# A change to a kernel

A Trainium2 kernel in Tile. Each change is traced through the code before it is run; then its result is given, and at the end why.

## The inputs

From the reference program:

~~~python
D_MODEL = 1024
BATCH = 1
SEQ = 256
DEPTH = 2
N_HEADS_ATTN = 8
HEAD_DIM = 64
N_KV_GROUPS = 2
HEADS_PER_GROUP = N_HEADS_ATTN // N_KV_GROUPS
D_ATTN = N_HEADS_ATTN * HEAD_DIM
D_KV = N_KV_GROUPS * HEAD_DIM
D_CONV = D_MODEL - D_ATTN
CONV_WIDTH = 3
CMP_BLOCK = 32
CMP_STRIDE = 16
CMP_OVERLAP = CMP_BLOCK // CMP_STRIDE
CMP_HIDDEN = 256
SEL_BLOCK = 64
SEL_RATIO = SEL_BLOCK // CMP_STRIDE
N_SELECT = 16
WINDOW = 512
Q_BLOCK = 128
ROPE_THETA = 500000.0
ROPE_DIM = HEAD_DIM // 4
D_FF = 2816
N_GATES = 3 * N_HEADS_ATTN
D_IN_PROJ = D_ATTN + 6 * D_KV + N_GATES + 3 * D_CONV
EPS = 1e-6
NEG_INF = -1e30
FORCE_SCORE = 1e9
MAX_POS_OFFSET = 1024
SCALE = 1.0 / math.sqrt(HEAD_DIM)
DEPTH_2 = 1
GRID_W = 64
CTX_LEN = 256
N_MOD = 6
F_GROUPS = 8
F_GROUP_DIM = 128
F_WIDTH = F_GROUPS * F_GROUP_DIM
D_INNER = 2 * D_MODEL
N_HEADS = D_INNER // HEAD_DIM
N_GROUPS = 4
HEADS_PER_GROUP_2 = N_HEADS // N_GROUPS
D_STATE = 128
BC_WIDTH = N_GROUPS * D_STATE
CONV_K = 5
CHUNK = 128
def setup_inputs(seed=0):
    out = dict(first_inputs(seed))
    for name, value in second_inputs(seed + 1).items():
        if name != "x":
            out[name + "_2"] = value
    return out
def setup_inputs(seed=0):
    import zlib
    import numpy as np
    out = dict(_drawn_inputs(seed))
    spreads = {}
    factors = {'cmp_pe_k': 8.0,
     'cmp_pe_v': 3.398,
     'ctx_2': 8.0,
     'c_ctx_2': 6.061,
     'b_mod_2': 3.707,
     'norm1_w_2': 7.136,
     'norm2_w_2': 3.548,
     'conv_b_2': 8.0,
     'd_skip_2': 64.0,
     'ssd_norm_w_2': 8.0,
     'b_router_2': 8.0,
     'b_gate_up_2': 8.0,
     'b_down_2': 42.027}
    for name, (base, spread) in spreads.items():
        noise = np.random.default_rng([zlib.crc32(name.encode()), seed]).standard_normal(out[name].shape)
        drawn = base * np.exp(spread * noise) if base else spread * noise
        out[name] = __import__('jax').numpy.asarray(drawn.astype(out[name].dtype))
    for name, factor in factors.items():
        out[name] = (out[name] * factor).astype(out[name].dtype)
    return out
~~~

## The kernel

This version passes the check below. Parts that the changes do not touch are left out, as marked.

~~~python
import math
import numpy as np
import concourse.bacc as bacc
import concourse.bass as bass
import concourse.tile as tile
from concourse import mybir
from concourse.bass_utils import run_bass_kernel_spmd
F32 = mybir.dt.float32
F32R = mybir.dt.float32r
I32 = mybir.dt.int32
U32 = mybir.dt.uint32
AF = mybir.ActivationFunctionType
OP = mybir.AluOpType
AX = mybir.AxisListType
PS = bass.MemoryType.PSUM
P = 128
D = 1024
KD = 8
NL = 2
FB = 11
CAP = 64
EB = 2
# ... lines 23 to 46 left out
    end = n * 16 + 31
# ... lines 48 to 149 left out
    for _ in g:
        pass
class Prog:
    def __init__(self, tc, A, out, stop=None, dbg=None):
        self.tc, self.nc, self.A, self.out = tc, tc.nc, A, out
# ... lines 155 to 157 left out
        self.xp, self.xraw, self.xspl = None, 0, 0
        self.dbg = dbg or {}
    def T(self, pool, shape, dt=F32, tag="t", bufs=None):
        self.n += 1
        kw = {} if bufs is None else {"bufs": bufs}
        return pool.tile(list(shape), dt, name=f"{tag}_{self.n}", tag=tag, **kw)
# ... lines 164 to 166 left out
    def mm(self):
        return self.T(self.ps, [P, 512], tag="A", bufs=4)
    def pb(self):
        return self.T(self.ps, [P, 512], tag="B", bufs=2)
    def tp(self):
        return self.T(self.ps, [P, 512], tag="T", bufs=2)
    def c(self, name):
        lo, hi = CST[name]
        return self.cst[:, lo:hi]
    def b4(self, shape, dt=F32):
        return self.T(self.sp, shape, dt, tag="b4", bufs=self.nb["b4"])
    def b2(self, shape, dt=F32):
        return self.T(self.sp, shape, dt, tag="b2", bufs=self.nb["b2"])
    def b1(self, shape, dt=F32):
        return self.T(self.sp, shape, dt, tag="b1", bufs=self.nb["b1"])
    def bs(self, shape, dt=F32):
        if math.prod(shape[1:]) <= 32:
            return self.T(self.sp, shape, dt, tag="bt", bufs=24)
        return self.T(self.sp, shape, dt, tag="bs", bufs=self.nb["bs"])
# ... lines 186 to 205 left out
    def units(self, src, nk, n):
        per = max(d for d in range(1, nk + 1) if nk % d == 0 and d * n <= 2048)
        for i in range(nk // per):
            h, l = self.weights(src[:, i * per * n:(i + 1) * per * n])
            yield [(i * per + k, h[:, k * n:(k + 1) * n], l[:, k * n:(k + 1) * n]) for k in range(per)]
    def kw(self, src, nk, n):
        return [(h, l) for u in self.units(src, nk, n) for _, h, l in u]
    def proj2(self, src, xT, n, tmajor=False):
        xh, xl = xT
        ps = [self.pb() for _ in range(2)]
# ... lines 216 to 230 left out
        t.matmul(ps, xh, wh, start=start, stop=False)
        t.matmul(ps, xh, wl, start=False, stop=False)
        t.matmul(ps, xl, wh, start=False, stop=stop)
    def row(self, src, n=D):
        r = self.b4([P, n])
        self.nc.scalar.dma_start(r, bass.AP(tensor=src.tensor, offset=src.offset, ap=[[0, P], [1, n]]))
        return r
    def rstd(self, ss, n, mul=1.0):
        nc = self.nc
        ms = self.bs([P, 1])
        k = 1.0 / (mul * mul)
        nc.vector.tensor_scalar(ms, ss, k / n, k * EPS, op0=OP.mult, op1=OP.add)
        r = self.bs([P, 1])
        nc.gpsimd.tensor_tensor(r, ms, self.c("mhalf")[:, 0:1], op=OP.pow)
        return r
    def split_T(self, xn, nk, xh, xl):
        nc = self.nc
        for k0 in range(0, nk, 4):
            ps = self.tp()
            for k in range(k0, k0 + 4):
                nc.tensor.transpose(ps[:, (k - k0) * P:(k - k0 + 1) * P], xn[:, k * P:(k + 1) * P], self.c("ident"))
# ... lines 252 to 255 left out
    def split2(self, n4, shape):
        mk = self.b4 if n4 else self.b2
        return mk(shape, F32R), mk(shape, F32R)
    def rstd2(self, s2, n, mul=1.0):
        nc = self.nc
        k = 1.0 / (mul * mul)
        m0 = self.bs([P, 1])
        nc.vector.tensor_scalar(m0, s2[:, 0:1], k / n, k * EPS, op0=OP.mult, op1=OP.add)
        nc.vector.scalar_tensor_tensor(m0, s2[:, 1:2], k / n, m0, op0=OP.mult, op1=OP.add)
        r = self.bs([P, 1])
        nc.gpsimd.tensor_tensor(r, m0, self.c("mhalf")[:, 0:1], op=OP.pow)
        return r
# ... lines 268 to 270 left out
        return tuple(self.T(self.lp, [P, KD, 2, P], F32R, tag=n, bufs=1) for n in ("xTh", "xTl"))
    def norm_t(self, t, nrm):
        nc = self.nc
        grow, xh, xl = nrm
        s2 = self.bs([P, 2])
        xn = self.b4([P, D])
        for n in range(2):
            sl = slice(n * 512, n * 512 + 512)
            nc.scalar.activation(xn[:, sl], self.x[t][:, sl], AF.Square, accum_out=s2[:, n:n + 1])
        r = self.rstd2(s2, D)
        for n in range(2):
            sl = slice(n * 512, n * 512 + 512)
            nc.vector.scalar_tensor_tensor(xn[:, sl], self.x[t][:, sl], r, grow[:, sl], op0=OP.mult, op1=OP.mult)
            self.split_T(xn[:, sl], 4, xh[:, n * 4:n * 4 + 4, t], xl[:, n * 4:n * 4 + 4, t])
    def post(self, t, acc, grow, mul):
        nc = self.nc
        s2 = self.bs([P, 2])
        y = self.b4([P, D])
        j = self.b2([P, 512])
        for n in range(2):
            nc.scalar.activation(j, acc[n], AF.Square, accum_out=s2[:, n:n + 1])
            sl = slice(n * 512, n * 512 + 512)
            nc.vector.tensor_tensor(y[:, sl], acc[n], grow[:, sl], op=OP.mult)
        r = self.rstd2(s2, D, mul)
        for n in range(2):
            sl = slice(n * 512, n * 512 + 512)
            nc.vector.scalar_tensor_tensor(self.x[t][:, sl], y[:, sl], r, self.x[t][:, sl], op0=OP.mult, op1=OP.add)
    def down(self, acc, lhs, w, t, first, last):
        wh, wl = w
        for c in range(2):
            h, l = lhs(c, t)
            for n in range(2):
                sl = slice(c * D + n * 512, c * D + n * 512 + 512)
                self.mm3(acc[t][n], h, l, wh[:, sl], wl[:, sl], first and c == 0, last and c == 1)
    def rows_gemm(self, srcs, lhs, after):
        acc = [[self.mm() for _ in range(2)] for _ in range(2)]
        nu = len(srcs)
        lag = []
        for u, src in enumerate(srcs):
# ... lines 310 to 321 left out
    def ffn(self, l, f, nrm, after):
        nc, A = self.nc, self.A
        _, xh, xl = nrm
        gpost = self.row(A[f + "_post"][l])
        acc = [[self.mm() for _ in range(2)] for _ in range(2)]
        act = {}
        def lhs(j):
            hh, hl = act[j]
            return lambda c, t: (hh[:, (2 * c + t) * P:(2 * c + t + 1) * P], hl[:, (2 * c + t) * P:(2 * c + t + 1) * P])
        for j in range(FB):
# ... lines 332 to 338 left out
                    nc.tensor.transpose(tp[:, (2 * c + t) * P:(2 * c + t + 1) * P], s[:, c * P:(c + 1) * P], self.c("ident"))
            hh, hl = self.split2(False, [P, 512])
# ... lines 341 to 376 left out
        nc.scalar.activation(hs, ang, AF.Sin, scale=0.5)
# ... lines 378 to 391 left out
    def mixer(self, l, nrm, after, fill=None, nfill=0.0):
        nc, A = self.nc, self.A
        V, S, TE = nc.vector, nc.scalar, nc.tensor
        ident = self.c("ident")
        _, xh, xl = nrm
# ... lines 397 to 414 left out
        vt = []
# ... lines 416 to 445 left out
        ah, al = self.split2(True, [P, 4, 2, P])
# ... lines 447 to 449 left out
        def cmp_prep():
# ... lines 451 to 458 left out
            for kv in range(2):
                src = x2[:, kv]
# ... lines 461 to 483 left out
            hT = self.bs([P, 2, 2, 32])
# ... lines 485 to 504 left out
        def cmp_att(t):
            pc = self.mm()
# ... lines 507 to 568 left out
        def att_end(t):
            o = self.b2([P, 512])
            ss = self.bs([P, 1])
# ... lines 572 to 592 left out
        def conv():
            cw = self.bs([P, 4, 4])
            S.dma_start(cw, A["conv_wg"][l])
            yh, yl = self.split2(True, [P, 4, 256])
            ssc = self.bs([P, 2, 4])
            for c in range(4):
                w = self.kw(A["win_c"][l * 4 + c], KD, 384)
                pa, pb = self.pb(), self.pb()
# ... lines 601 to 627 left out
            for t in range(2):
                ss = self.bs([P, 1])
                V.tensor_reduce(ss, ssc[:, t], axis=AX.X, op=OP.add)
                r = self.rstd(ss, 512)
                o = self.b4([P, D])
                for n in range(2):
                    ps = self.pb()
                    for c in range(4):
                        sl = slice((c % 2) * D + n * 512, (c % 2) * D + n * 512 + 512)
                        self.mm3(ps, yh[:, c, t * P:(t + 1) * P], yl[:, c, t * P:(t + 1) * P],
                                 w[c // 2][0][:, sl], w[c // 2][1][:, sl], c == 0, c == 3)
                        yield 0.65
                    S.activation(o[:, n * 512:n * 512 + 512], ps, AF.Copy, scale=r)
                oc.append(o)
        def dense():
            if fill is not None:
# ... lines 644 to 646 left out
        gpost = self.row(A["mix_post"][l])
        w = [self.weights(A["wout"][l * 4 + q]) for q in range(2)]
        for t in range(2):
            acc = []
            for n in range(2):
                ps = self.mm()
                for c in range(4):
                    sl = slice((c % 2) * D + n * 512, (c % 2) * D + n * 512 + 512)
                    self.mm3(ps, ah[:, c, t], al[:, c, t], w[c // 2][0][:, sl], w[c // 2][1][:, sl], c == 0, c == 3)
                o = oc[t][:, n * 512:n * 512 + 512]
                V.tensor_tensor(o, o, ps, op=OP.add)
                acc.append(o)
            self.post(t, acc, gpost, 1.0)
            after(t)
    def mod_vectors(self):
        nc, A = self.nc, self.A
        V, S = nc.vector, nc.scalar
        cs = []
        for name in ("c", "c_ctx"):
            c = self.row(A[name])
            th = self.b4([P, D])
            S.activation(th, c, AF.Tanh, scale=0.5)
            V.scalar_tensor_tensor(c, th, 1.0, c, op0=OP.add, op1=OP.mult)
            V.tensor_scalar(c, c, 0.5, None, op0=OP.mult)
            cs.append(c)
        mv = self.T(self.cp, [P, 48], tag="modv")
# ... lines 673 to 676 left out
        for u in range(24):
            w = self.raw(A["w_mod"][u])
            for q in range(2):
                ch = u * 2 + q
                ww = w[:, q * D:(q + 1) * D]
                if ch < 16:
                    j = self.b4([P, D])
                    V.scalar_tensor_tensor(j, ww, 1.0, cs[1], op0=OP.mult, op1=OP.mult, accum_out=mc[:, ch:ch + 1])
                V.scalar_tensor_tensor(ww, ww, 1.0, cs[0], op0=OP.mult, op1=OP.mult, accum_out=mv[:, ch:ch + 1])
            yield 1
        V.tensor_tensor(mv, mv, bm, op=OP.add)
        V.tensor_tensor(mc, mc, bm[:, 0:16], op=OP.add)
        n1 = self.bs([P, 8])
        S.dma_start(n1, A["norm1"])
        self.a1 = self.T(self.cp, [P, 8], tag="a1")
        self.a1c = self.T(self.cp, [P, 8], tag="a1c")
# ... lines 693 to 698 stand in the diff
        s2 = self.bs([P, 2])
        y = self.b4([P, D])
        for n in range(2):
            sl = slice(n * 512, n * 512 + 512)
            nc.scalar.activation(y[:, sl], x[:, sl], AF.Square, accum_out=s2[:, n:n + 1])
        r = self.rstd2(s2, D)
        for n in range(2):
            sl = slice(n * 512, n * 512 + 512)
            nc.vector.tensor_scalar(y[:, sl], x[:, sl], r, None, op0=OP.mult)
            ps = self.tp()
            v = self.b2([P, 4, P])
            for i in range(4):
                k = n * 4 + i
                nc.tensor.transpose(ps[:, i * P:(i + 1) * P], y[:, k * P:(k + 1) * P], self.c("ident"))
# ... lines 713 to 715 left out
            nc.scalar.copy(h, v)
            nc.vector.tensor_tensor(xl[:, n * 4:n * 4 + 4, t], v, h.bitcast(F32), op=OP.subtract)
    def fm(self, w, X, m=P):
        TE = self.nc.tensor
        ps = self.pb()
        xh, xl = X
        for k in range(KD):
# ... lines 723 to 726 left out
            TE.matmul(ps[0:m, 0:256], wl, mh, start=False, stop=k == KD - 1)
        return ps
    def conv_silu(self, ps, ch, out):
        nc = self.nc
        cw = self.cw2[:, ch]
        acc = self.b1([P, 256])
        nc.scalar.activation(acc, ps[:, 0:256], AF.Identity, scale=cw[:, 2:3], bias=cw[:, 5:6])
        for k in (1, 3, 0, 4):
            d = k - 2
            o = slice(max(0, -d), 256 - max(0, d))
            i = slice(max(0, d), 256 - max(0, -d))
            nc.vector.scalar_tensor_tensor(acc[:, o], ps[:, i], cw[:, k:k + 1], acc[:, o], op0=OP.mult, op1=OP.add)
        th = self.b1([P, 256])
        nc.scalar.activation(th, acc, AF.Tanh)
        nc.vector.scalar_tensor_tensor(out, th, 1.0, acc, op0=OP.add, op1=OP.mult)
    def ssd_dt(self, X):
        nc, A = self.nc, self.A
        V, S, TE = nc.vector, nc.scalar, nc.tensor
        w = self.kw(A["win2_dt"], KD, 64)
        ps = self.fm(w, X, 64)
        z = self.b1([64, 256])
        V.tensor_scalar(z, ps[0:64, 0:256], self.dtc[0:64, 0:1], None, op0=OP.add)
        e = self.b1([64, 256])
        S.activation(e, z, AF.Abs)
        S.activation(e, e, AF.Exp, scale=-1.0)
        r = self.b1([64, 256])
        V.tensor_scalar(r, e, 2.0, None, op0=OP.add)
        V.reciprocal(r, r)
        V.tensor_tensor(r, e, r, op=OP.mult)
        r2 = self.b1([64, 256])
        V.tensor_tensor(r2, r, r, op=OP.mult)
        q = self.b1([64, 256])
# ... lines 759 to 762 left out
        V.tensor_tensor(q, q, r, op=OP.mult)
        V.scalar_tensor_tensor(q, z, 0.0, q, op0=OP.max, op1=OP.add)
        V.tensor_scalar(z, q, self.dtc[0:64, 1:2], None, op0=OP.mult)
        tp = self.tp()
        for i, src in enumerate((q, z)):
# ... lines 768 to 777 left out
                nc.tensor.transpose(tp[:, i * P:(i + 1) * P], f[:, t * P:(t + 1) * P], self.c("ident"))
# ... lines 779 to 804 left out
        nc, A = self.nc, self.A
        V, S = nc.vector, nc.scalar
# ... lines 807 to 821 left out
        V.tensor_tensor(wt, wt, dt, op=OP.mult)
        self.cX, self.cwt = X, wt
        yield 4
    def context(self, g):
        nc, A = self.nc, self.A
        V, S, TE = nc.vector, nc.scalar, nc.tensor
        X, wt = self.cX, self.cwt
        bt = self.b2([P, 2, 2, P])
        tp = None
        for d, ps in enumerate(self.chunks(A["win2_b"][g], X)):
# ... lines 832 to 841 left out
        for d in range(2):
            ps = self.pb()
            for t in range(2):
                xw = self.b2([P, 512])
# ... lines 846 to 852 left out
        nc, A = self.nc, self.A
        V, S = nc.vector, nc.scalar
# ... lines 855 to 869 left out
        S.dma_start(dsk, bass.AP(tensor=A["d_skip"].tensor, offset=A["d_skip"].offset, ap=[[0, P], [1, 32]]))
# ... lines 871 to 874 left out
    def ssd_feed(self, g, X, G):
        V, S, TE = self.nc.vector, self.nc.scalar, self.nc.tensor
        A = self.A
        ident = self.c("ident")
        G["BT"], G["CT"] = [], []
        tp = None
        for d, ps in enumerate(self.chunks(A["win2_b"][g], X)):
# ... lines 882 to 890 left out
        for d, ps in enumerate(self.chunks(A["win2_c"][g], X)):
# ... lines 892 to 898 left out
        V, S = self.nc.vector, self.nc.scalar
# ... lines 900 to 907 left out
    def ssd_core(self, g, G, ssz):
        nc, A = self.nc, self.A
        V, S, TE = nc.vector, nc.scalar, nc.tensor
        ident = self.c("ident")
# ... lines 912 to 926 left out
        for d in range(2):
            h0 = self.b2([P, 512])
            nc.sync.dma_start(h0, self.hctx[d, g])
            xw = self.b2([P, 512])
# ... lines 931 to 940 left out
        for t in range(2):
            yd = self.mm()
            ms = [[], []]
            for hf in range(2):
                ps = self.mm()
                for d in range(2):
                    hh = d * 32 + g * 8 + hf * 4
# ... lines 948 to 982 left out
    def ssd_out(self, g, G, o_ssd):
        nc, A = self.nc, self.A
        V, S, TE = nc.vector, nc.scalar, nc.tensor
        yh, yl = self.split2(True, [P, 4, 2, P])
        gw = self.sd["gw"]
        for c0 in (0, 2):
# ... lines 989 to 993 left out
            for c in (c0, c0 + 1):
                src = tp[:, (c - c0) * 256:(c - c0) * 256 + 256]
# ... lines 996 to 1002 left out
        for t in range(2):
            for n in range(2):
                ps = self.pb()
                for c in range(4):
                    sl = slice((c % 2) * D + n * 512, (c % 2) * D + n * 512 + 512)
# ... lines 1008 to 1014 left out
    def four_u(self, X, U):
        for n in range(2):
            ps = self.proj2(self.A["win2_f"][n], X, 512)
            for t in range(2):
                self.nc.scalar.copy(U[t][:, n * 512:n * 512 + 512], ps[t])
            yield 10.4
    def fourier(self, U, uh, ul):
        nc = self.nc
        V, S, TE = nc.vector, nc.scalar, nc.tensor
        dft = self.T(self.sp, [P, 1280], tag="dft", bufs=1)
        S.dma_start(dft, self.A["dft"])
        for g in range(8):
            ps = self.mm()
# ... lines 1028 to 1030 left out
            S.copy(a, ps)
            yield 1.7
            p2 = self.mm()
# ... lines 1034 to 1036 left out
            S.copy(h, p2[:, 0:256])
            V.tensor_tensor(ul[:, g].rearrange("p t n -> p (t n)"), p2[:, 0:256], h.bitcast(F32), op=OP.subtract)
            yield 0.9
    def gate_proj(self, name, X, dst):
        V, S = self.nc.vector, self.nc.scalar
        for n in range(2):
            ps = self.proj2(self.A[name][n], X, 512)
            for t in range(2):
                m = dst[t][:, n * 512:n * 512 + 512]
                S.activation(m, ps[t], AF.Tanh, scale=0.5)
                V.tensor_scalar(m, m, 0.5, 0.5, op0=OP.mult, op1=OP.add)
            yield 10.4
    def second(self, X):
        nc, A = self.nc, self.A
        V, S, TE = nc.vector, nc.scalar, nc.tensor
        ssz = self.T(self.yp, [P, 2, 4], tag="ssz", bufs=1)
        o_ssd = [self.T(self.yp, [P, D], tag="ossd", bufs=2) for _ in range(2)]
        U = [self.T(self.yp, [P, D], tag="U", bufs=2) for _ in range(2)]
        self.ssd_begin(X)
        Gs = [{} for _ in range(4)]
# ... lines 1057 to 1068 left out
    def tail2(self, X, ssz, o_ssd, U, G3, after):
        nc, A = self.nc, self.A
        V, S, TE = nc.vector, nc.scalar, nc.tensor
        uh, ul = (self.T(self.sp, [P, 8, 2, P], F32R, tag=n, bufs=1) for n in ("hch", "hcl"))
        gf = [self.b4([P, D]) for _ in range(2)]
        gs = [self.b4([P, D]) for _ in range(2)]
        def dense():
            yield from self.ssd_out(3, G3, o_ssd)
# ... lines 1077 to 1083 stand in the diff
            r = self.rstd(s2, 2048)
            V.scalar_tensor_tensor(gs[t], o_ssd[t], r, gs[t], op0=OP.mult, op1=OP.mult)
        mh, ml = self.xT()
        def mixed(t, acc):
            for n in range(2):
                sl = slice(n * 512, n * 512 + 512)
                m = gf[t][:, sl]
                V.tensor_tensor(m, m, acc[n], op=OP.mult)
                V.tensor_tensor(m, m, gs[t][:, sl], op=OP.add)
# ... lines 1093 to 1095 left out
        def done(t, acc):
            for n in range(2):
                sl = slice(n * 512, n * 512 + 512)
                tmp = self.b2([P, 512])
                V.tensor_tensor(tmp, acc[n], g1[:, sl], op=OP.mult)
                V.tensor_tensor(self.x[t][:, sl], self.x[t][:, sl], tmp, op=OP.add)
# ... lines 1102 to 1143 stand in the diff
            V.max_index(idx, top, lg)
            idf = self.bs([P, 8])
            V.tensor_copy(idf, idx)
            e4 = self.bs([P, 4])
            nm = self.bs([P, 1])
# ... lines 1149 to 1283 stand in the diff
        ident = self.c("ident")
        over = self.bs([P, 32])
        V.tensor_scalar(over, cnt, -float(CAP), 0.0, op0=OP.add, op1=OP.max)
        mx = self.bs([P, 1])
        V.tensor_reduce(mx, over, axis=AX.X, op=OP.max)
# ... lines 1289 to 1291 left out
        with tc.If(ovf > 0):
# ... lines 1293 to 1298 left out
            for t in range(2):
                V.scalar_tensor_tensor(wo[:, :, t], posm[t], float(CAP), Wt[t], op0=OP.is_ge, op1=OP.mult)
            nc.sync.dma_start(wd.rearrange("e p t -> p e t"), wo)
            hT = self.T(self.sp, [P, KD, 2, P], tag="xg", bufs=2)
            for t in range(2):
                y = self.b4([P, D])
                V.tensor_tensor(y, hh[t].bitcast(F32), hl[t].bitcast(F32), op=OP.add)
                for k0 in (0, 4):
                    tp = self.tp()
                    for k in range(k0, k0 + 4):
                        TE.transpose(tp[:, (k - k0) * P:(k - k0 + 1) * P], y[:, k * P:(k + 1) * P], ident)
                    V.tensor_copy(hT[:, k0:k0 + 4, t], tp.rearrange("p (k t) -> p k t", k=4))
            with tc.For_i(0, 32) as e:
# ... lines 1312 to 1314 left out
                with tc.If(ne > 0):
                    we = self.T(self.sp, [P, 2], tag="we", bufs=1)
                    nc.sync.dma_start(we, wd[bass.ds(e, 1)].rearrange("a p t -> p (a t)"))
                    aT = self.T(self.sp, [P, KD, 2, P], tag="xg", bufs=2)
                    vg, vu = self.b4([P, 2, 512]), self.b4([P, 2, 512])
                    va = {(gu, t): (vg, vu)[gu][:, t] for gu in range(2) for t in range(2)}
                    for nb in range(2):
                        for gu in range(2):
                            blk = gu * 2 + nb
                            bt = self.b2([P, 512])
                            src = A["b_gu_rows"][bass.ds(e, 1), blk * 512:blk * 512 + 512]
                            nc.sync.dma_start(bt, src.to_broadcast([P, 512]))
                            ps = [self.mm() for _ in range(2)]
                            for u in range(2):
                                raw = self.T(self.wp, [P, 2048], tag="raw", bufs=NRAW)
                                nc.sync.dma_start(raw, A["w_gu"].rearrange("(e b) p n -> e b p n", b=4)[bass.ds(e, 1), blk, :, u * 2048:u * 2048 + 2048]
                                                  .rearrange("a p n -> (a p) n"))
                                for t in range(2):
                                    for k in range(4):
                                        TE.matmul(ps[t], hT[:, u * 4 + k, t], raw[:, k * 512:k * 512 + 512],
                                                  start=u == 0 and k == 0, stop=u == 1 and k == 3)
                            for t in range(2):
                                V.tensor_tensor(va[gu, t], ps[t], bt, op=OP.add)
                        for t in range(2):
                            gt, up = va[0, t], va[1, t]
                            V.tensor_scalar(gt, gt, 7.0, None, op0=OP.min)
                            V.tensor_scalar(up, up, 7.0, -7.0, op0=OP.min, op1=OP.max)
                            V.scalar_tensor_tensor(up, up, 1.0, gt, op0=OP.add, op1=OP.mult)
                            S.activation(gt, gt, AF.Sigmoid, scale=1.702)
                            V.tensor_tensor(up, up, gt, op=OP.mult)
                            tp = self.tp()
                            for c in range(4):
                                TE.transpose(tp[:, c * P:(c + 1) * P], up[:, c * P:(c + 1) * P], ident)
                            V.tensor_copy(aT[:, nb * 4:nb * 4 + 4, t], tp.rearrange("p (k t) -> p k t", k=4))
                    for n in range(2):
                        ps = [self.mm() for _ in range(2)]
                        for u in range(2):
                            raw = self.T(self.wp, [P, 2048], tag="raw", bufs=NRAW)
                            nc.sync.dma_start(raw, A["w_dn"].rearrange("(e b) p n -> e b p n", b=2)[bass.ds(e, 1), n, :, u * 2048:u * 2048 + 2048]
                                              .rearrange("a p n -> (a p) n"))
                            for t in range(2):
                                for k in range(4):
                                    TE.matmul(ps[t], aT[:, u * 4 + k, t], raw[:, k * 512:k * 512 + 512],
                                              start=u == 0 and k == 0, stop=u == 1 and k == 3)
                        for t in range(2):
# ... lines 1360 to 1377 stand in the diff
    def run(self):
        tc, nc, A = self.tc, self.nc, self.A
        with tc.tile_pool(name="cp", bufs=1) as cp, tc.tile_pool(name="wp", bufs=2) as wp, \
                tc.tile_pool(name="psum", bufs=1, space=PS) as ps:
            self.cp, self.wp, self.ps = cp, wp, ps
# ... lines 1383 to 1386 left out
            self.cst = self.T(cp, [P, ncst], tag="cst")
            nc.scalar.dma_start(self.cst, A["cst"])
            self.body()
    def finish(self):
        for t in range(2):
# ... lines 1392 to 1397 stand in the diff
        nc.vector.tensor_scalar(self.cw2, self.cw2, 0.5, None, op0=OP.mult)
        self.dtc = self.T(self.cp, [64, 2], tag="dtc")
        nc.scalar.dma_start(self.dtc, A["dtc"])
        nc.scalar.activation(self.dtc[:, 1:2], self.dtc[:, 1:2], AF.Exp)
        nc.vector.tensor_scalar(self.dtc[:, 1:2], self.dtc[:, 1:2], -1.0, None, op0=OP.mult)
        with self.tc.tile_pool(name="lp", bufs=1) as self.lp:
            with self.phase("sp1", b4=8, b2=15, b1=12, bs=12) as self.sp:
                X = self.first()
                if self.stop in ("ffn", "mix", "first"):
                    return self.finish()
            with self.tc.tile_pool(name="yp", bufs=1) as self.yp:
                with self.phase("sp3", b4=5, b2=16, b1=8, bs=10) as self.sp:
                    rest = self.second(X)
                with self.phase("sp4", b4=6, b2=6, b1=4, bs=10) as self.sp:
# ... lines 1412 to 1429 stand in the diff
        self.identr = self.T(self.sp, [P, P], F32R, tag="identr")
        nc.vector.tensor_copy(self.identr, self.c("ident"))
        self.cneg2 = self.T(self.sp, [P, 2 * P], F32R, tag="cneg2")
        for b in range(2):
            nc.vector.tensor_copy(self.cneg2[:, b * P:(b + 1) * P], self.c("cneg"))
        z = self.b4([1, 640])
# ... lines 1436 to 1438 left out
        if self.stop == "only2":
# ... lines 1440 to 1444 left out
            for t in range(2):
                self.mod_norm_t(t, self.x[t], self.a1, self.modv[:, 0:8], X)
# ... lines 1447 to 1453 left out
        for i in range(3 * NL):
            l = i // 3
            last = i == 3 * NL - 1
            nxt = {}
            def after(t):
                if last:
                    if t == 0:
                        nxt["X"] = self.xT()
                    self.mod_norm_t(t, self.x[t], self.a1, self.modv[:, 0:8], nxt["X"])
                    return
                if t == 0:
                    name, ll = names[i + 1]
                    nxt["n"] = self.norm_begin(A[name][ll])
                self.norm_t(t, nxt["n"])
# ... lines 1468 to 1478 left out
            nrm = nxt.get("n")
            if (self.stop, i) in (("ffn", 0), ("mix", 1), ("first", 5)):
                return
        return nxt["X"]
# ... lines 1483 to 1485 left out
    A = {k: nc.dram_tensor(k, v.shape, mybir.dt.from_np(v.dtype), kind="ExternalInput").ap() for k, v in arr.items()}
# ... lines 1487 to 1492 left out
~~~

## The check

Each version is built for the chip and then run in the instruction-level simulator with its race detector on. The run must end, and the outputs must be finite and agree with the reference within bounds. A version can fail by a data race, a semaphore race, a deadlock, NaN or inf, wrong values, a read of memory that it has not written, or a refusal by the build. The simulator fills memory that was never written with NaN and refuses most reads of bytes that still belong to an earlier tile. Tile gives a tile its slot at its first write; tiles of one tag take their slots in the order in which the code first writes them, while other ready work may be reordered; a deadlock over slots is found when the kernel is built.

## Change 1, to the kernel above

~~~diff
--- before.py
+++ after.py
@@ -693,6 +693,18 @@
         V.scalar_tensor_tensor(self.a1, mv[:, 8:16], 1.0, n1, op0=OP.add, op1=OP.mult)
         V.scalar_tensor_tensor(self.a1c, mc[:, 8:16], 1.0, n1, op0=OP.add, op1=OP.mult)
         self.modv, self.modc = mv, mc
+        n2 = self.bs([P, 8])
+        S.dma_start(n2, A["norm2"])
+        v = self.b1([P, 4, 8])
+        V.scalar_tensor_tensor(v[:, 0], mv[:, 32:40], 1.0, n2, op0=OP.add, op1=OP.mult)
+        V.tensor_copy(v[:, 1], mv[:, 24:32])
+        V.tensor_copy(v[:, 2], mv[:, 40:48])
+        V.tensor_copy(v[:, 3], mv[:, 16:24])
+        tp = self.tp()
+        nc.tensor.transpose(tp[0:32, 0:P], v.rearrange("p a b -> p (a b)"), self.c("ident"))
+        vt = self.bs([32, P])
+        S.copy(vt, tp[0:32, 0:P])
+        nc.sync.dma_start(self.mrows.rearrange("a (b p) -> (a b) p", p=P), vt)
     def mod_norm_t(self, t, x, a, sh, X):
         nc = self.nc
         xh, xl = X
@@ -1077,7 +1089,7 @@
             yield from self.gate_proj("win2_gs", X, gs)
             yield from self.gate_proj("win2_gf", X, gf)
         weave((self.fourier(U, uh, ul), 20.8), (dense(), 53))
-        g1 = self.row_bcast(self.modv[:, 16:24])
+        g1 = self.row(self.mrows[3])
         for t in range(2):
             s2 = self.bs([P, 1])
             V.tensor_reduce(s2, ssz[:, t], axis=AX.X, op=OP.add)
@@ -1102,42 +1114,45 @@
             after(t)
         drain(self.rows_gemm([A["w_o"][q] for q in range(4)],
                              lambda u, c, t: (mh[:, u * 2 + c, t], ml[:, u * 2 + c, t]), done))
-    def experts(self, a2, sh2, g2):
+    def moe_begin(self):
         nc, A = self.nc, self.A
         V, S, TE = nc.vector, nc.scalar, nc.tensor
         ident = self.c("ident")
-        sp = self.sp
-        hh, hl = [], []
-        hT = self.T(sp, [P, KD, 2, P], tag="xg", bufs=2)
-        for t in range(2):
-            ss = self.bs([P, 1])
-            y = self.b4([P, D])
-            S.activation(y, self.x[t], AF.Square, accum_out=ss)
-            r = self.rstd(ss, D)
-            V.scalar_tensor_tensor(y, self.x[t], r, a2, op0=OP.mult, op1=OP.mult)
-            V.tensor_tensor(y, y, sh2, op=OP.add)
-            h = self.T(sp, [P, D], F32R, tag="h2h", bufs=2)
-            l = self.T(sp, [P, D], F32R, tag="h2l", bufs=2)
-            S.copy(h, y)
-            V.tensor_tensor(l, y, h.bitcast(F32), op=OP.subtract)
-            hh.append(h)
-            hl.append(l)
-            for k0 in (0, 4):
-                tp = self.tp()
-                for k in range(k0, k0 + 4):
-                    TE.transpose(tp[:, (k - k0) * P:(k - k0 + 1) * P], y[:, k * P:(k + 1) * P], ident)
-                V.tensor_copy(hT[:, k0:k0 + 4, t], tp.rearrange("p (k t) -> p k t", k=4))
+        mp = self.mp
         wr = self.b1([P, KD, 32])
         S.dma_start(wr, A["w_router"])
         br = self.bs([P, 32])
         S.dma_start(br, bass.AP(tensor=A["b_router"].tensor, offset=A["b_router"].offset, ap=[[0, P], [1, 32]]))
-        Wt, mask, posm = [], [], []
-        for t in range(2):
-            ps = self.tp()
-            for k in range(KD):
-                TE.matmul(ps[:, 0:32], hT[:, k, t], wr[:, k], start=k == 0, stop=k == KD - 1)
+        bd = self.b4([32, D])
+        S.dma_start(bd, A["b_down"])
+        self.bgu = self.T(mp, [P, 32, 16], tag="bgu", bufs=1)
+        S.dma_start(self.bgu, A["b_gu"])
+        a2, sh2 = self.row(self.mrows[0]), self.row(self.mrows[1])
+        self.hh, self.hl, self.Wt, self.posm, mask = [], [], [], [], []
+        for t in range(2):
+            s2 = self.bs([P, 2])
+            y = self.b4([P, D])
+            h = self.T(mp, [P, D], F32R, tag="h2h", bufs=2)
+            l = self.T(mp, [P, D], F32R, tag="h2l", bufs=2)
+            for n in range(2):
+                sl = slice(n * 512, n * 512 + 512)
+                S.activation(y[:, sl], self.x[t][:, sl], AF.Square, accum_out=s2[:, n:n + 1])
+            r = self.rstd2(s2, D)
+            pl = self.tp()
+            for n in range(2):
+                sl = slice(n * 512, n * 512 + 512)
+                V.scalar_tensor_tensor(y[:, sl], self.x[t][:, sl], r, a2[:, sl], op0=OP.mult, op1=OP.mult)
+                V.tensor_tensor(y[:, sl], y[:, sl], sh2[:, sl], op=OP.add)
+                S.copy(h[:, sl], y[:, sl])
+                tp = self.pb()
+                for k in range(4):
+                    TE.transpose(tp[:, k * P:(k + 1) * P], y[:, (n * 4 + k) * P:(n * 4 + k + 1) * P], ident)
+                hT = self.b2([P, 4, P])
+                V.tensor_copy(hT.rearrange("p k t -> p (k t)"), tp)
+                for k in range(4):
+                    TE.matmul(pl[:, 0:32], hT[:, k], wr[:, n * 4 + k], start=n + k == 0, stop=n * 4 + k == 7)
             lg = self.bs([P, 32])
-            V.tensor_tensor(lg, ps[:, 0:32], br, op=OP.add)
+            V.tensor_tensor(lg, pl[:, 0:32], br, op=OP.add)
             top = self.bs([P, 8])
             V.max(top, lg)
             idx = self.bs([P, 8], U32)
@@ -1149,135 +1164,182 @@
             V.tensor_scalar(nm, top[:, 0:1], -1.0, None, op0=OP.mult)
             den = self.bs([P, 1])
             S.activation(e4, top[:, 0:4], AF.Exp, bias=nm, accum_out=den)
+            m = self.T(mp, [P, 32], tag="mask", bufs=2)
+            mj = [m] + [self.bs([P, 32]) for _ in range(3)]
+            for j in range(4):
+                V.tensor_scalar(mj[j], self.c("iota32"), idf[:, j:j + 1], None, op0=OP.is_equal)
+            w = self.T(mp, [P, 32], tag="Wt", bufs=2)
             V.reciprocal(den, den)
             V.tensor_scalar(e4, e4, den, None, op0=OP.mult)
-            w = self.T(sp, [P, 32], tag="Wt", bufs=2)
-            m = self.T(sp, [P, 32], tag="mask", bufs=2)
-            for j in range(4):
-                mj = m if j == 0 else self.bs([P, 32])
-                wj = w if j == 0 else self.bs([P, 32])
-                V.tensor_scalar(mj, self.c("iota32"), idf[:, j:j + 1], None, op0=OP.is_equal)
-                V.tensor_scalar(wj, mj, e4[:, j:j + 1], None, op0=OP.mult)
-                if j:
-                    V.tensor_tensor(m, m, mj, op=OP.add)
-                    V.tensor_tensor(w, w, wj, op=OP.add)
-            Wt.append(w)
+            V.tensor_scalar(w, m, e4[:, 0:1], None, op0=OP.mult)
+            for j in range(1, 4):
+                V.scalar_tensor_tensor(w, mj[j], e4[:, j:j + 1], w, op0=OP.mult, op1=OP.add)
+                V.tensor_tensor(m, m, mj[j], op=OP.add)
+            self.Wt.append(w)
             mask.append(m)
+            V.tensor_tensor(l, y, h.bitcast(F32), op=OP.subtract)
+            self.hh.append(h)
+            self.hl.append(l)
         pc = self.tp()
         self.cum(pc[:, 0:32], [("tlt", mask[0])])
         self.cum(pc[:, 32:64], [("tlt", mask[1]), ("ones", mask[0])])
         self.cum(pc[:, 64:96], [("ones", mask[0]), ("ones", mask[1])])
         for t in range(2):
-            p = self.T(sp, [P, 32], tag="posm", bufs=2)
+            p = self.T(mp, [P, 32], tag="posm", bufs=2)
             V.scalar_tensor_tensor(p, pc[:, t * 32:t * 32 + 32], 1.0, mask[t], op0=OP.add, op1=OP.mult)
             V.tensor_scalar(p, p, 1.0, None, op0=OP.subtract)
-            posm.append(p)
-        cnt = self.T(sp, [P, 32], tag="cnt", bufs=1)
-        V.tensor_copy(cnt, pc[:, 64:96])
-        acc = [[self.mm() for _ in range(2)] for _ in range(2)]
-        bd = self.b4([32, D])
-        S.dma_start(bd, A["b_down"])
+            self.posm.append(p)
+        self.cnt = self.T(mp, [P, 32], tag="cnt", bufs=1)
+        V.tensor_copy(self.cnt, pc[:, 64:96])
+        self.acc = [[self.mm() for _ in range(2)] for _ in range(2)]
         for t in range(2):
             tp = self.tp()
-            TE.transpose(tp[0:32, 0:P], Wt[t], ident)
+            TE.transpose(tp[0:32, 0:P], self.Wt[t], ident)
             wT = self.bs([32, P])
             V.tensor_copy(wT, tp[0:32, 0:P])
             for n in range(2):
-                TE.matmul(acc[t][n], wT, bd[:, n * 512:n * 512 + 512], start=True, stop=False)
-        bgu = self.T(sp, [P, 32, 16], tag="bgu", bufs=1)
-        S.dma_start(bgu, A["b_gu"])
+                TE.matmul(self.acc[t][n], wT, bd[:, n * 512:n * 512 + 512], start=True, stop=False)
+    def dispatch(self, e0):
+        V, S, TE = self.nc.vector, self.nc.scalar, self.nc.tensor
+        Dm = []
+        for t in range(2):
+            d = self.T(self.sp, [P, EB, CAP], F32R, tag="Dm", bufs=4)
+            V.tensor_tensor(d, self.c("iota64")[:, None, :].to_broadcast([P, EB, CAP]),
+                            self.posm[t][:, e0:e0 + EB, None].to_broadcast([P, EB, CAP]), op=OP.is_equal)
+            Dm.append(d)
+        xg = self.T(self.sp, [P, KD, EB, 2, CAP], F32R, tag="xg", bufs=2)
+        for k in range(KD):
+            ps = self.tp()
+            for i, src in enumerate((self.hh, self.hl)):
+                for t in range(2):
+                    TE.matmul(ps[:, i * EB * CAP:(i + 1) * EB * CAP], src[t][:, k * P:(k + 1) * P],
+                              Dm[t].rearrange("p e s -> p (e s)"), start=t == 0, stop=t == 1)
+            S.copy(xg[:, k].rearrange("p e i s -> p i e s"), ps[:, 0:2 * EB * CAP].rearrange("p (i e s) -> p i e s", i=2, e=EB))
+        return Dm, xg
+    def expert_maps(self, e, Dm):
+        V, TE = self.nc.vector, self.nc.tensor
+        tp = self.tp()
+        dd = []
+        for t in range(2):
+            d2 = self.bs([P, 2, CAP])
+            V.tensor_copy(d2, Dm[t][:, e % EB, None, :].bitcast(F32).to_broadcast([P, 2, CAP]))
+            d2 = d2.rearrange("p a s -> p (a s)")
+            TE.transpose(tp[:, t * P:(t + 1) * P], d2, self.c("ident"))
+            dd.append(d2)
+        for t in range(2):
+            TE.matmul(tp[:, 256:257], dd[t], self.Wt[t][:, e:e + 1], start=t == 0, stop=t == 1)
+        DT = self.T(self.sp, [P, 256], F32R, tag="DT", bufs=2)
+        V.tensor_copy(DT, tp[:, 0:256])
+        wrow = self.bs([P, 1])
+        V.tensor_copy(wrow, tp[:, 256:257])
+        return DT, wrow
+    def block_gemm(self, lhs, src):
+        TE = self.nc.tensor
+        ps = self.pb()
+        for u in self.units(src, KD, 512):
+            for k, h, l in u:
+                TE.matmul(ps, lhs(k), h, start=k == 0, stop=False)
+                TE.matmul(ps, lhs(k), l, start=False, stop=k == KD - 1)
+        return ps
+    def experts(self):
+        nc, A = self.nc, self.A
+        V, S, TE = nc.vector, nc.scalar, nc.tensor
         eye2 = self.c("eye2")
-        for e0 in range(0, 32, EB):
-            Dm = []
-            for t in range(2):
-                d = self.T(sp, [P, EB, CAP], F32R, tag="Dm", bufs=4)
-                V.tensor_tensor(d, self.c("iota64")[:, None, :].to_broadcast([P, EB, CAP]),
-                                posm[t][:, e0:e0 + EB, None].to_broadcast([P, EB, CAP]), op=OP.is_equal)
-                Dm.append(d)
-            xg = self.T(sp, [P, KD, EB, 2, CAP], F32R, tag="xg", bufs=2)
-            for k in range(KD):
-                ps = self.tp()
-                for i, src in enumerate((hh, hl)):
-                    for t in range(2):
-                        TE.matmul(ps[:, i * EB * CAP:(i + 1) * EB * CAP], src[t][:, k * P:(k + 1) * P],
-                                  Dm[t].rearrange("p e s -> p (e s)"), start=t == 0, stop=t == 1)
-                S.copy(xg[:, k].rearrange("p e i s -> p i e s"), ps[:, 0:2 * EB * CAP].rearrange("p (i e s) -> p i e s", i=2, e=EB))
-            for e in range(e0, e0 + EB):
-                q = e - e0
-                tp = self.tp()
-                dd = []
+        late = []
+        def step(f=None):
+            if late:
+                late.pop(0)()
+            if f is not None:
+                late.append(f)
+        def gate_up(st, nb, gu):
+            e = st["e"]
+            ps = self.block_gemm(lambda k: st["xg"][:, k, e % EB].rearrange("p i s -> p (i s)"),
+                                 A["w_gu"][e * 4 + gu * 2 + nb])
+            gs = self.b2([P, 512])
+            S.copy(gs, ps)
+            def end():
+                if gu == 0:
+                    st["tp"] = self.tp()
+                tp = st["tp"]
+                for c in range(4):
+                    TE.matmul(tp[:, gu * 256 + c * 64:gu * 256 + c * 64 + 64], gs[:, c * P:(c + 1) * P], eye2,
+                              start=True, stop=True)
+                if gu == 0:
+                    return
+                if nb == 0:
+                    st["act"] = self.T(self.sp, [P, 8, 2, CAP], F32R, tag="act", bufs=2)
+                t3 = tp.rearrange("p (a c s) -> p a c s", a=2, c=4)
+                gt, up = self.b1([P, 4, CAP]), self.b1([P, 4, CAP])
+                for v, q in ((gt, 0), (up, 1)):
+                    b = self.bgu[:, e, q * 8 + nb * 4:q * 8 + nb * 4 + 4, None].to_broadcast([P, 4, CAP])
+                    V.tensor_tensor(v, t3[:, q], b, op=OP.add)
+                V.tensor_scalar(gt, gt, 7.0, None, op0=OP.min)
+                V.tensor_scalar(up, up, 7.0, -7.0, op0=OP.min, op1=OP.max)
+                sg = self.b1([P, 4, CAP])
+                S.activation(sg, gt, AF.Sigmoid, scale=1.702)
+                V.scalar_tensor_tensor(up, up, 1.0, gt, op0=OP.add, op1=OP.mult)
+                V.tensor_tensor(up, up, sg, op=OP.mult)
+                ah = st["act"][:, nb * 4:nb * 4 + 4, 0]
+                S.copy(ah, up)
+                V.tensor_tensor(st["act"][:, nb * 4:nb * 4 + 4, 1], up, ah.bitcast(F32), op=OP.subtract)
+            return end
+        def down(st, n):
+            e = st["e"]
+            ps = self.block_gemm(lambda k: st["act"][:, k].rearrange("p i s -> p (i s)"), A["w_dn"][e * 2 + n])
+            yh, yl = self.split2(False, [P, 512])
+            S.activation(yh, ps, AF.Copy, scale=st["w"])
+            V.scalar_tensor_tensor(yl, ps, st["w"], yh.bitcast(F32), op0=OP.mult, op1=OP.subtract)
+            def end():
                 for t in range(2):
-                    d2 = self.bs([P, 2, CAP])
-                    V.tensor_copy(d2, Dm[t][:, q, None, :].bitcast(F32).to_broadcast([P, 2, CAP]))
-                    d2 = d2.rearrange("p a s -> p (a s)")
-                    TE.transpose(tp[:, t * P:(t + 1) * P], d2, ident)
-                    dd.append(d2)
-                for t in range(2):
-                    TE.matmul(tp[:, 256:257], dd[t], Wt[t][:, e:e + 1], start=t == 0, stop=t == 1)
-                DT = self.T(sp, [P, 256], F32R, tag="DT", bufs=2)
-                V.tensor_copy(DT, tp[:, 0:256])
-                wrow = self.bs([P, 1])
-                V.tensor_copy(wrow, tp[:, 256:257])
-                act = self.T(sp, [P, 8, 2, CAP], F32R, tag="act", bufs=2)
-                for nb in range(2):
-                    tp = self.tp()
-                    for gu in range(2):
-                        w = self.kw(A["w_gu"][e * 4 + gu * 2 + nb], KD, 512)
-                        ps = self.pb()
-                        for k in range(KD):
-                            xk = xg[:, k, q].rearrange("p i s -> p (i s)")
-                            TE.matmul(ps, xk, w[k][0], start=k == 0, stop=False)
-                            TE.matmul(ps, xk, w[k][1], start=False, stop=k == KD - 1)
-                        gs = self.b2([P, 512])
-                        S.copy(gs, ps)
-                        for c in range(4):
-                            TE.matmul(tp[:, gu * 256 + c * 64:gu * 256 + c * 64 + 64], gs[:, c * P:(c + 1) * P], eye2,
-                                      start=True, stop=True)
-                    t3 = tp.rearrange("p (a c s) -> p a c s", a=2, c=4)
-                    gt, up = self.b1([P, 4, CAP]), self.b1([P, 4, CAP])
-                    for v, gu in ((gt, 0), (up, 1)):
-                        b = bgu[:, e, gu * 8 + nb * 4:gu * 8 + nb * 4 + 4, None].to_broadcast([P, 4, CAP])
-                        V.tensor_tensor(v, t3[:, gu], b, op=OP.add)
-                    V.tensor_scalar(gt, gt, 7.0, None, op0=OP.min)
-                    V.tensor_scalar(up, up, 7.0, -7.0, op0=OP.min, op1=OP.max)
-                    sg = self.b1([P, 4, CAP])
-                    S.activation(sg, gt, AF.Sigmoid, scale=1.702)
-                    V.scalar_tensor_tensor(up, up, 1.0, gt, op0=OP.add, op1=OP.mult)
-                    V.tensor_tensor(up, up, sg, op=OP.mult)
-                    ah = act[:, nb * 4:nb * 4 + 4, 0]
-                    S.copy(ah, up)
-                    V.tensor_tensor(act[:, nb * 4:nb * 4 + 4, 1], up, ah.bitcast(F32), op=OP.subtract)
-                yh = self.b4([P, D], F32R)
-                yl = self.b4([P, D], F32R)
+                    d = st["DT"][:, t * P:(t + 1) * P]
+                    TE.matmul(self.acc[t][n], d, yh, start=False, stop=False)
+                    TE.matmul(self.acc[t][n], d, yl, start=False, stop=e == 31)
+            return end
+        prev = None
+        nxt = self.dispatch(0)
+        for e in range(32):
+            if e % EB == 0:
+                Dm, xg = nxt
+            st = {"e": e, "xg": xg}
+            step(gate_up(st, 0, 0))
+            step(gate_up(st, 0, 1))
+            if prev is not None:
                 for n in range(2):
-                    w = self.kw(A["w_dn"][e * 2 + n], KD, 512)
-                    ps = self.pb()
-                    for c in range(8):
-                        ac = act[:, c].rearrange("p i s -> p (i s)")
-                        TE.matmul(ps, ac, w[c][0], start=c == 0, stop=False)
-                        TE.matmul(ps, ac, w[c][1], start=False, stop=c == 7)
-                    sl = slice(n * 512, n * 512 + 512)
-                    S.activation(yh[:, sl], ps, AF.Copy, scale=wrow)
-                    V.scalar_tensor_tensor(yl[:, sl], ps, wrow, yh[:, sl].bitcast(F32), op0=OP.mult, op1=OP.subtract)
-                    for t in range(2):
-                        TE.matmul(acc[t][n], DT[:, t * P:(t + 1) * P], yh[:, sl], start=False, stop=False)
-                        TE.matmul(acc[t][n], DT[:, t * P:(t + 1) * P], yl[:, sl], start=False, stop=e == 31)
+                    step(down(prev, n))
+            st["DT"], st["w"] = self.expert_maps(e, Dm)
+            step(gate_up(st, 1, 0))
+            if e % EB == EB - 1 and e < 31:
+                nxt = self.dispatch(e + 1)
+            step(gate_up(st, 1, 1))
+            prev = st
+        step()
+        for n in range(2):
+            step(down(prev, n))
+        step()
+    def moe_end(self):
+        nc, A = self.nc, self.A
+        V, S = nc.vector, nc.scalar
+        g2 = self.row(self.mrows[2])
+        fw = self.row(A["final_norm"])
         moe = []
         for t in range(2):
             m = self.b4([P, D])
             for n in range(2):
-                S.copy(m[:, n * 512:n * 512 + 512], acc[t][n])
+                (S.copy if n else V.tensor_copy)(m[:, n * 512:n * 512 + 512], self.acc[t][n])
             moe.append(m)
-        self.overflow(hh, hl, Wt, posm, cnt, moe)
-        fw = self.row(A["final_norm"])
-        for t in range(2):
-            V.tensor_tensor(moe[t], moe[t], g2, op=OP.mult)
-            V.tensor_tensor(self.x[t], self.x[t], moe[t], op=OP.add)
-            ss = self.bs([P, 1])
-            S.activation(moe[t], self.x[t], AF.Square, accum_out=ss)
-            r = self.rstd(ss, D)
-            V.scalar_tensor_tensor(moe[t], self.x[t], r, fw, op0=OP.mult, op1=OP.mult)
-            nc.sync.dma_start(self.out[t], moe[t])
+        self.overflow(self.hh, self.hl, self.Wt, self.posm, self.cnt, moe)
+        for t in range(2):
+            s2 = self.bs([P, 2])
+            for n in range(2):
+                sl = slice(n * 512, n * 512 + 512)
+                V.tensor_tensor(moe[t][:, sl], moe[t][:, sl], g2[:, sl], op=OP.mult)
+                V.tensor_tensor(self.x[t][:, sl], self.x[t][:, sl], moe[t][:, sl], op=OP.add)
+                S.activation(moe[t][:, sl], self.x[t][:, sl], AF.Square, accum_out=s2[:, n:n + 1])
+            r = self.rstd2(s2, D)
+            for n in range(2):
+                sl = slice(n * 512, n * 512 + 512)
+                V.scalar_tensor_tensor(moe[t][:, sl], self.x[t][:, sl], r, fw[:, sl], op0=OP.mult, op1=OP.mult)
+                nc.sync.dma_start(self.out[t][:, sl], moe[t][:, sl])
     def overflow(self, hh, hl, Wt, posm, cnt, moe):
         tc, nc, A = self.tc, self.nc, self.A
         V, S, TE = nc.vector, nc.scalar, nc.tensor
@@ -1360,18 +1422,6 @@
                             sl = slice(n * 512, n * 512 + 512)
                             V.scalar_tensor_tensor(moe[t][:, sl], ps[t], we[:, t:t + 1], moe[t][:, sl],
                                                    op0=OP.mult, op1=OP.add)
-    def row_bcast(self, v, r=None):
-        nc = self.nc
-        if r is None:
-            r = self.b4([P, D])
-        for n in range(2):
-            dg = self.b2([P, 4, P])
-            nc.vector.tensor_tensor(dg, self.c("ident")[:, None, :].to_broadcast([P, 4, P]),
-                                    v[:, n * 4:n * 4 + 4, None].to_broadcast([P, 4, P]), op=OP.mult)
-            ps = self.mm()
-            nc.tensor.matmul(ps, self.c("ones"), dg.rearrange("p a b -> p (a b)"), start=True, stop=True)
-            nc.scalar.copy(r[:, n * 512:n * 512 + 512], ps)
-        return r
     def phase(self, name, **nb):
         self.nb = nb
         return self.tc.tile_pool(name=name, bufs=1)
@@ -1392,6 +1442,7 @@
             self.nc.sync.dma_start(self.out[t], self.x[t])
     def body(self):
         nc, A = self.nc, self.A
+        self.mrows = self.tc.dram_tile([4, D], F32, name="mrows")
         self.hctx = self.tc.dram_tile([2, 4, P, 512], F32, name="hctx")
         self.cw2 = self.T(self.cp, [P, 32, 6], tag="cw2")
         nc.scalar.dma_start(self.cw2, A["conv2"])
@@ -1412,18 +1463,15 @@
                     self.tail2(X, *rest, after=lambda t: None)
         if self.stop in ("only2", "second"):
             return self.finish()
-        with self.phase("sp5", b4=5, b2=3, b1=4, bs=8) as self.sp, \
-                self.tc.tile_pool(name="xw", bufs=1) as self.xp:
-            self.xspl = 1
-            a2v = self.bs([P, 8])
-            n2 = self.bs([P, 8])
-            nc.scalar.dma_start(n2, A["norm2"])
-            nc.vector.scalar_tensor_tensor(a2v, self.modv[:, 32:40], 1.0, n2, op0=OP.add, op1=OP.mult)
-            a2 = self.row_bcast(a2v)
-            sh2 = self.row_bcast(self.modv[:, 24:32])
-            g2 = self.T(self.sp, [P, D], tag="g2", bufs=1)
-            self.row_bcast(self.modv[:, 40:48], g2)
-            self.experts(a2, sh2, g2)
+        pool = self.tc.tile_pool
+        with pool(name="mp", bufs=1) as self.mp, pool(name="xw", bufs=1) as self.xp:
+            self.xraw, self.xspl = 2, 2
+            with self.phase("sp5", b4=5, b2=3, b1=1, bs=4) as self.sp:
+                self.moe_begin()
+            with self.phase("sp6", b2=7, b1=4, bs=6) as self.sp:
+                self.experts()
+        with self.phase("sp7", b4=8, b2=3, b1=4, bs=8) as self.sp:
+            self.moe_end()
     def first(self):
         nc, A = self.nc, self.A
         self.rope_tables()
~~~

### Trace

1. Hunks in order.
- Hunk 693: `mod_vectors` builds `v` [P,4,8], transposes it into a "T" bank, copies to `vt` [32,P] and stores to DRAM `mrows` [4,1024].
- Hunk 1077: `g1` becomes a DMA broadcast of `mrows[3]`.
- Hunks 1102 and 1149: `moe_begin`; `h2h`, `h2l`, `mask`, `Wt`, `posm`, `cnt`, `bgu` move to pool `mp`; the router goes per half through `pl` ("T"), `tp` ("B"), `hT` ("b2").
- Hunk 1149: `dispatch`, `expert_maps`, `block_gemm`, a pipelined `experts` with the queue `late`, and `moe_end`.
- Hunk 1360: `row_bcast` removed.
- Hunk 1392: `mrows` declared.
- Hunk 1412: pools `mp`, `xw` around phases sp5 and sp6; `moe_end` runs in sp7 after both are closed; `xraw, xspl = 2, 2`.

2. Layout of `mrows`. `v` flattened has column a·8+b, so the transpose gives row a·8+b, column p. The destination `"a (b p) -> (a b) p"` puts it at `mrows[a, b·128+p]`. The old `row_bcast` gave `r[:, k·128+p] = v[p,k]`, the same order. Rows: 0 is a2 (mv 32:40 with n2), 1 is sh2 (24:32), 2 is g2 (40:48), 3 is g1 (16:24). The reads `mrows[0]`, `[1]`, `[2]`, `[3]` match those roles. All four `v` slices are written after `mv += bm`, and `mrows` is declared at the top of `body`, before `first()`.

3. Is the read in `row` ordered after the store? The store is on `nc.sync`, the reads on `nc.scalar` through a hand-built AP with the tensor and offset of `mrows[i]`. The Trainium skill, "DMA: Bandwidth & Descriptors", states that only the completion semaphore orders one DMA after another. The AP names the tile's tensor, and the store is traced before every read, so a read-after-write is visible to the dependency tracking. This access stays noted as a risk, not a finding.

4. Slots in sp5 (b4=5, b2=3, b1=1, bs=4). b4: `bd`, `a2`, `sh2`, `y` twice make 5 of 5. b1: `wr` only. b2: `hT` four times, each freed after its 4 matmuls. Tag choice in `bs`: `br`, `lg`, `mj`, `top`, `s2` have at most 32 free elements and take "bt" with 24 slots. Only `wT` [32,128] takes "bs". Per t about 13 "bt" tiles are made; over both t with `br` that is about 27. The wrap needs t=0's early tiles (`s2`, `m0`, `r`) to be free, and they are by then.

5. PSUM in `moe_begin`. `pl` holds one "T" bank over k = 0..7, with `start=n + k == 0` true only for the first matmul and `stop` at index 7. The transposes go to "B" banks, so no `first_mm` lands in `pl`'s bank midway. The Trainium skill, "PSUM — Partial Sum Buffer", warns about exactly that clearing. `lg` frees `pl`; then `pc` and the two `tp` cycle through 2 banks. `acc` takes all 4 "A" banks and holds them until `moe_end`; `experts` uses no `mm()`.

6. Routing arithmetic. `w = m·e4[0]` is read while `m` still holds mask 0; each `mj[j]` is added to `w` and to `m` afterwards. The sums equal the old ones. `l = y − h` reads all of `h` after both halves are copied.

7. Pipeline by hand, e=0. `step(gu(0,0))` queues end00. `step(gu(0,1))` runs end00, which allocates `st["tp"]`=T_a. `expert_maps` then takes T_b while T_a is live, and frees it through the copies to `DT` and `wrow`, which need nothing later. `step(gu(1,0))` runs end01 and frees T_a. `step(gu(1,1))` runs end10 (T_c). Two banks suffice.

8. e=1. `gu(0,0)` runs end11 of e0, finishing `act` of e0. `gu(0,1)` runs end00 (T_d). `down(prev,0)` runs end01 of e1, freeing T_d and allocating the second `act`. `down(prev,1)` runs down-end 0. `expert_maps` writes the second `DT`; `gu(1,0)` runs down-end 1. `dispatch(2)` cycles 8 "T" tiles with none held, since end10 has not run yet. For `DT` at e=2: e0's last reader ran in iteration 1, so 2 slots hold. `act` at e=2 reuses e0's slot, last read by the down gemms of iteration 1. `Dm` holds 4: the old pair's readers precede `dispatch`. `xg` holds 2.

9. b2 in sp6 (7 slots): at most two `gs` and two `yh`/`yl` pairs are live, so 6 or fewer. b1 takes 3 of 4. Tail: `step()` runs end11 of e31 before the first down gemm reads `act`; `stop=e == 31` falls on the last matmul of each `acc[t][n]`. The closures bind `nb`, `gu`, `n`, `e` as function locals, so no late binding occurs. The bodies of `weights` and the effect of `xraw=2, xspl=2` are left out.

10. Pool lifetimes. The line `with pool(name="mp", bufs=1) as self.mp, pool(name="xw", bufs=1) as self.xp:` covers sp5 and sp6 only. `with self.phase("sp7", ...)` stands at the same indentation, so `mp` has exited before `moe_end` is traced. `moe_end` calls `self.overflow(self.hh, self.hl, self.Wt, self.posm, self.cnt, moe)`. The first five arguments were allocated with `self.T(mp, ...)`.

11. Are those reads executed? `V.tensor_scalar(over, cnt, -float(CAP), 0.0, ...)` comes before `tc.If(ovf > 0)`, so `cnt` is read on every run. Inside the `If`, `posm[t]`, `Wt[t]`, `hh[t]` and `hl[t]` are read as well, and they are traced whether or not the branch runs. In the passing version all of these lived in `sp` while `overflow` was traced. Now each is an access to a tile whose pool has been left, and no line copies them into sp7. No printed line closes this.

12. What follows from it? Two routes exist. In the first, the pool exit releases the tiles and the builder rejects an instruction on a released tile, which is a refusal before any run. In the second, the instruction is emitted and sp7 is placed over the freed range. `g2`, `fw` and `moe` (4 KiB each per partition) are written there before `over` is computed. `mp` holds 16 KiB of `h2h`/`h2l`, 2 KiB of `bgu` and under 1 KiB of small tags. Whether `cnt` lies under a written sp7 slot depends on placement, which cannot be formed here. The read would then hit another tile's bytes or be unordered against their writes. The Trainium skill does not say which route applies.

13. Remaining places. In `moe_end`, `S.copy` and `V.tensor_copy` read different `acc` tiles, hence different banks. b4 there holds `g2`, `fw`, `moe`×2, and later `vg`, `vu` or `y`, within 8. The `acc` banks are freed before `overflow` calls `mm()`. The space total for sp6 depends on the unseen weight buffers.

14. Weighing. Slots, banks and indices close. The certain defect is the use of `mp` tiles after `mp` has closed, first the unconditional read of `cnt`. It appears in program text at trace time, so a refusal by the build is the earliest and likeliest way to meet it; a stale read in the simulator is next. The `mrows` broadcast and the larger weight buffers rank below. The forecast is a refusal by the build.

Verdict before the run: the build refuses it (chance of passing: 10 in 100).

### Result

The version deadlocked.

~~~text
DeadlockException: Deadlock detected!
  line 1536, in kernel: with tile.TileContext(nc) as tc:
~~~

## Trying a fix

Steps 10 and 11 of the trace found this fault. `DeadlockException` at line 1536, the `TileContext` exit, shows that it traced but could not be scheduled: sp7's tiles wait for the last use of closed `mp`'s tiles, such as `cnt`, while that use in `overflow` needs sp7's `over`. A repair must keep `mp` open throughout sp7.

~~~diff
--- before.py
+++ after.py
@@ -1465,12 +1465,13 @@
             return self.finish()
         pool = self.tc.tile_pool
-        with pool(name="mp", bufs=1) as self.mp, pool(name="xw", bufs=1) as self.xp:
-            self.xraw, self.xspl = 2, 2
-            with self.phase("sp5", b4=5, b2=3, b1=1, bs=4) as self.sp:
-                self.moe_begin()
-            with self.phase("sp6", b2=7, b1=4, bs=6) as self.sp:
-                self.experts()
-        with self.phase("sp7", b4=8, b2=3, b1=4, bs=8) as self.sp:
-            self.moe_end()
+        with pool(name="mp", bufs=1) as self.mp:
+            with pool(name="xw", bufs=1) as self.xp:
+                self.xraw, self.xspl = 2, 2
+                with self.phase("sp5", b4=5, b2=3, b1=1, bs=4) as self.sp:
+                    self.moe_begin()
+                with self.phase("sp6", b2=7, b1=4, bs=6) as self.sp:
+                    self.experts()
+            with self.phase("sp7", b4=8, b2=3, b1=4, bs=8) as self.sp:
+                self.moe_end()
     def first(self):
         nc, A = self.nc, self.A
~~~

With `mp` open, sp7 lies beside its tiles, so `over` no longer waits for the last use of its own input. `xw` still closes before sp7, whose b4, b2 and xg take about 54 KiB per partition beside roughly 19 KiB of `mp`; that should fit. The slots of sp5 and sp6 close by the trace's count. What remains is a second deadlock in left-out code, or a race on the `mrows` broadcast, and both rank low. Chance of passing: 85 in 100.

The patched version passed the check.

The pass confirms that the nesting of the pools was the fault and bears out the sums for space; the patched version was not run on a chip. It cures the fault. It gives up only reuse of `mp`'s bytes in sp7. "A repair must keep `mp` open" is too strong: the five groups of tiles in a pool that encloses sp7, such as `cp`, would also outlive their readers, if the space there allows it.

## Why change 1 failed

The rule that decides is Tile's: by default, each tile of a pool that lies on the bytes of a closed pool waits for the last use of all of that pool's tiles. A use after the `with` block still counts. It comes from Tile and the code's nesting, not from a skill page. Before the change these tiles lived in `sp`, still open while `overflow` was traced, so no tile of a later pool could take their bytes.

On a chip. The build stops while the instructions are being ordered, so no program exists and nothing reaches a chip.

The trace in hindsight. Steps 10 and 11 found the faulty lines. Step 12 went wrong with "Two routes exist": a builder that "rejects an instruction on a released tile", or a read of another tile's bytes. Both assume that leaving the `with` block ends the wait on the tiles. The missing question was whether a late reader of an `mp` tile also needs an sp7 tile. It does: `over` comes from `self.bs`, and `y`, written from `hh[t]` and `hl[t]`, comes from `self.b4`. The message does not name the tiles and the placement is not printed.

Step 14 says "Slots, banks and indices close". That count was made tag by tag and left out waits between pools on the same bytes, and its ranking, which puts a refusal first and a stale read next, never names a deadlock. The `mrows` access of step 3 is unchanged in the patched version, which passed with the race detector on, so it is not what failed here.

To carry over. When a change splits a phase across pools, follow every tile passed onward to its last reader and check that its pool's `with` block still encloses that reader. If it does not, and the reader also needs a tile of the next pool that may lie on the same bytes, expect a deadlock at build.
